# A change to a kernel

A Trainium2 kernel in Tile for eight cores. Each change is traced through the code before it is run; then its result is given, and at the end why.

## The inputs

From the reference program:

~~~python
D_MODEL = 1024
BATCH = 1
SEQ = 1024
DEPTH = 1
DEC_BATCH = 1
DEC_SEQ = 256
PAST_LEN = 128
D_PLE = 256
D_CONV = D_MODEL // 2
D_RWKV = D_MODEL // 2
HEAD_SIZE = 64
N_HEADS = D_RWKV // HEAD_SIZE
LORA_W = 64
LORA_A = 64
LORA_G = 128
D_FF = 11 * D_MODEL // 4
NORM_EPS = 1e-6
GN_EPS = HEAD_SIZE * 1e-5
IN_SIZES = (D_CONV, D_CONV, D_CONV, D_RWKV, D_RWKV, D_RWKV,
            LORA_W + LORA_A, LORA_W + LORA_A, LORA_G, D_MODEL, D_MODEL)
IN_COLS = sum(IN_SIZES)
kernel_name = 'hybrid_bidir_conv_rwkv7_encoder'
_drawn_inputs = setup_float32
def setup_float32(seed: int = 0) -> dict:
    key = jax.random.key(0)
    ks = iter(jax.random.split(key, 48))
    L = DEPTH
    def nrm(shape, scale):
        return scale * jax.random.normal(next(ks), shape, jnp.float32)
    def gain(shape):
        return 1.0 + nrm(shape, 0.05)
    return {
        'x_prompt': nrm((BATCH, SEQ, D_MODEL), 1.0),
        'x_sample': nrm((DEC_BATCH, DEC_SEQ, D_MODEL), 1.0),
        'p_prompt': nrm((DEPTH, BATCH, SEQ, D_PLE), 1.0),
        'p_sample': nrm((DEPTH, DEC_BATCH, DEC_SEQ, D_PLE), 1.0),
        'norm_mix_pre': gain((L, D_MODEL)),
        'norm_mix_post': gain((L, D_MODEL)),
        'norm_ffn_pre': gain((L, D_MODEL)),
        'norm_ffn_post': gain((L, D_MODEL)),
        'norm_ple_post': gain((L, D_MODEL)),
        'w_in': nrm((L, D_MODEL, IN_COLS), D_MODEL ** -0.5),
        'conv_w': nrm((L, 3, D_CONV), 3 ** -0.5),
        'conv_b': nrm((L, D_CONV), 0.02),
        'w_branch_a': nrm((L, D_CONV, D_MODEL), D_CONV ** -0.5),
        'shift_mu': jax.random.uniform(next(ks), (L, 2, LORA_W + LORA_A), jnp.float32, 0.2, 0.8),
        'decay_w0': -3.0 + nrm((L, 2, D_RWKV), 1.5),
        'decay_w2': nrm((L, 2, LORA_W, D_RWKV), 0.1),
        'iclr_a0': nrm((L, 2, D_RWKV), 0.5),
        'iclr_a2': nrm((L, 2, LORA_A, D_RWKV), LORA_A ** -0.5),
        'gate_g2': nrm((L, LORA_G, D_RWKV), LORA_G ** -0.5),
        'k_k': 0.85 + nrm((L, D_RWKV), 0.05),
        'k_a': 1.0 + nrm((L, D_RWKV), 0.05),
        'r_k': nrm((L, N_HEADS, HEAD_SIZE), 0.1),
        'gn_w': gain((L, D_RWKV)),
        'gn_b': nrm((L, D_RWKV), 0.02),
        'w_branch_b': nrm((L, D_RWKV, D_MODEL), D_RWKV ** -0.5),
        'w_out': nrm((L, D_MODEL, D_MODEL), D_MODEL ** -0.5),
        'w_up': nrm((L, D_MODEL, 2 * D_FF), D_MODEL ** -0.5),
        'ffn_conv_w': nrm((L, 3, 2 * D_FF), 3 ** -0.5),
        'ffn_conv_b': nrm((L, 2 * D_FF), 0.02),
        'w_down': nrm((L, D_FF, D_MODEL), D_FF ** -0.5),
        'w_ple': nrm((L, D_PLE, D_MODEL), D_PLE ** -0.5),
        'w_ple_gate': nrm((L, D_MODEL, D_MODEL), D_MODEL ** -0.5),
    }
def setup_float32(seed=0):
    import zlib
    import numpy as np
    out = dict(_drawn_inputs(seed))
    spreads = {}
    factors = {'conv_b': 4.466,
     'decay_w2': 3.699,
     'k_k': 3.633,
     'k_a': 3.395,
     'gn_w': 3.322,
     'gn_b': 8.0,
     'ffn_conv_b': 3.845}
    for name, (base, spread) in spreads.items():
        noise = np.random.default_rng([zlib.crc32(name.encode()), seed]).standard_normal(out[name].shape)
        drawn = base * np.exp(spread * noise) if base else spread * noise
        out[name] = __import__('jax').numpy.asarray(drawn.astype(out[name].dtype))
    for name, factor in factors.items():
        out[name] = (out[name] * factor).astype(out[name].dtype)
    return out
def setup_inputs():
    return {k: jnp.asarray(v).astype(jnp.bfloat16) for k, v in setup_float32(0).items()}
~~~

## The kernel

This version passes the check below. Parts that the changes do not touch are left out, as marked.

~~~python
import contextlib
import math
import ml_dtypes
import numpy as np
import concourse.bass as bass
from concourse import mybir
from concourse.replica_groups import CoreAddress, get_dma_mask_from_physical, logical_to_physical_core_id
BF = mybir.dt.bfloat16
F32 = mybir.dt.float32
I32 = mybir.dt.int32
ACT = mybir.ActivationFunctionType
ALU = mybir.AluOpType
AX = mybir.AxisListType
P = 128
KO = 8
CDEC = math.exp(-0.5)
UW = 1288
NL = 166
LH = 168
NF = 164
def input_shard_spec():
    h8 = ("core_a", "core_b", "hbm")
# ... lines 23 to 42 left out
    def put(name, a):
        nonlocal off
        a = np.asarray(a, dtype=np.float32).reshape(128, -1)
        cols[name] = (off, off + a.shape[1])
        parts.append(a)
        off += a.shape[1]
# ... lines 49 to 73 left out
def _mask_table():
    m = np.ones((8, 40, 1), dtype=np.float32)
    m[0, 0:2] = 0
    m[7, 2:4] = 0
    m[0, 4:6] = 0
    m[7, 38:40] = 0
    return m.reshape(8 * 40, 1).astype(ml_dtypes.bfloat16)
def kernel(tc, ins, outs):
    nc = tc.nc
    V, S, G, T, SY = nc.vector, nc.scalar, nc.gpsimd, nc.tensor, nc.sync
# ... lines 84 to 86 left out
    CW = ctab.shape[1]
    pid_s = nc.sync.partition_id()
    RG = [list(range(8))]
    def preload(name):
        tc.keep_in_program_order(S.preload_act_table_set(name))
    def tt(eng, out, a, b, op):
        return eng.tensor_tensor(out, a, b, op)
    def rsqrt_newton(pool, out, x, shape, tag, iters=2):
        y = pool.tile(shape, F32, name=f"nwy_{tag}", tag=f"nwy{shape[-1]}", bufs=2)
        t = pool.tile(shape, F32, name=f"nwt_{tag}", tag=f"nwt{shape[-1]}", bufs=2)
        V.tensor_scalar(y[:].bitcast(I32), x.bitcast(I32), 1, None, ALU.logical_shift_right)
        V.tensor_scalar(y[:].bitcast(I32), y[:].bitcast(I32), -1.0, float(0x5F3759DF), ALU.mult, ALU.add)
        for it in range(iters):
            V.scalar_tensor_tensor(t[:], x, -0.5, y[:], ALU.mult, ALU.mult)
            tt(V, t[:], t[:], y[:], ALU.mult)
            dst = out if it == iters - 1 else y[:]
            V.scalar_tensor_tensor(dst, t[:], 1.5, y[:], ALU.add, ALU.mult)
    with (
        tc.sbuf_pool(name="pers", bufs=1) as pp,
        tc.sbuf_pool(name="wts", bufs=1) as wp,
        tc.psum_pool(name="ps", bufs=1) as psp,
        contextlib.ExitStack() as ctx,
    ):
        cyc = [0]
        def psw(shape, dt=F32):
            return psp.tile(shape, dt, name="psw", tag="w", bufs=5)
        def psd(shape, dt=F32):
            return psp.tile(shape, dt, name="psd", tag="d", bufs=3)
        def psx(shape, dt=F32):
            cyc[0] += 1
            return psw(shape, dt) if cyc[0] % 8 < 5 else psd(shape, dt)
        ct = pp.tile([P, CW], BF, name="ct")
        def cc(name):
            a, b = ccol[name]
            return ct[:, a:b]
        ident = cc("ident")
        u_own = pp.tile([P, KO, LH], BF, name="u_own")
        yb = pp.tile([P, 4, NL], BF, name="yb", tag="yb")
        tg = pp.tile([P, 16, NL], BF, name="tg")
        ma = pp.tile([P, KO, NL], BF, name="ma")
        xe = pp.tile([P, KO, LH], BF, name="xe")
        xo = xe[:, :, 1:167]
        pT = pp.tile([P, 2, NF], BF, name="pT")
        vec = pp.tile([P, 58], F32, name="vec")
        fcv = pp.tile([P, 4, 44], F32, name="fcv")
        send = pp.tile([P, 8, NL], BF, name="send")
        recv = pp.tile([P, 8, NL], BF, name="recv")
        bcon = pp.tile([P, 4], F32, name="bcon")
        V.memset(bcon[:, 0:1], 1e-6)
        V.memset(bcon[:, 1:2], -0.5)
        G.memset(send[:], 0.0)
        WB = 5
        wq = []
        def wblk(src3, parts=P, pool=None, tag="wblk", bufs=WB, after=None):
            t = (pool or wp).tile([P, 4096], BF, name="wblk", tag=tag, bufs=bufs)
            a, b = src3.shape[1], src3.shape[2]
            if after is not None:
                S.copy(t[0:1, 0:1], after)
            v = t[0:parts, 0:a * b].rearrange("p (a b) -> p a b", a=a)
            nc.sync.dma_start(out=v, in_=src3)
            return v
        w_in = ins["w_in"][0]
        def win_cols(c0, n):
            return w_in[:, c0:c0 + n].rearrange("(ko ki) n -> ki ko n", ki=P)
        kp_cm = tc.sbuf_pool(name="wkv", bufs=1, side="left")
        kp = kp_cm.__enter__()
        ka_cm = tc.sbuf_pool(name="wkva", bufs=1, side="right")
        ka = ka_cm.__enter__()
        if True:
            uT = kp.tile([P, KO, 1280], BF, name="uT", tag="U20")
            xab = kp.tile([P, 2, 1024], BF, name="xab", tag="X0")
            xa, xb = xab[:, 0, :], xab[0:40, 1, :]
            mk = ka.tile([40, 1], BF, name="mk")
# ... lines 160 to 168 left out
            v1 = ka.tile([64, P], BF, name="v1")
            nc.scalar.dma_start(out=v1[0:8, :], in_=ins["norm_mix_pre"][0].rearrange("(r c) -> r c", c=P))
            nc.scalar.dma_start(out=v1[56:58, :], in_=ins["shift_mu"][0])
            wA = kp.tile([P, KO, 576], BF, name="wA", tag="W10")
            nc.scalar.dma_start(out=wA[:, :, 192:576], in_=win_cols(3072, 384))
            nc.scalar.dma_start(out=ct[:, P:], in_=cdram[:, P:])
            preload("natural_log_exp_and_others")
            xs = kp.tile([P, 10, 1024], BF, name="xs", tag="B20")
            for i in range(10):
                src = ins["x_prompt"][0, 128 * i:128 * (i + 1), :] if i < 8 else ins["x_sample"][0, 128 * (i - 8):128 * (i - 7), :]
                nc.sync.dma_start(out=xs[:, i, :], in_=src)
                if i == 1:
# ... lines 181 to 189 left out
            hb = kp.tile([P, 5, 64], BF, name="hb")
            for q, nm in enumerate(("k_k", "k_a", "r_k", "gn_w", "gn_b")):
                src = ins[nm][0:1, 0, :] if nm == "r_k" else ins[nm][0:1, :]
                nc.sync.dma_start(out=hb[:, q, :], in_=src.to_broadcast([P, 64]))
            wl2 = ka.tile([P, 2, P], BF, name="wl2")
            brow = ka.tile([P, 2, 2, 64], BF, name="brow")
# ... lines 196 to 201 left out
            g2 = ka.tile([P, 64], BF, name="g2")
            nc.sync.dma_start(out=g2[:], in_=ins["gate_g2"][0])
            v2 = ka.tile([44, 4, P], BF, name="v2")
            nc.sync.dma_start(out=v2[:, 0:3, :], in_=ins["ffn_conv_w"][0].rearrange("t (r c) -> r t c", c=P))
            nc.sync.dma_start(out=v2[:, 3, :], in_=ins["ffn_conv_b"][0].rearrange("(r c) -> r c", c=P))
            pv = psd([P, 64], BF)
            T.transpose(pv[:, 0:58], v1[0:58, :], ident[0:58, 0:58])
            V.tensor_copy(vec[:], pv[:, 0:58])
            V.tensor_scalar(xb, xb, mk[:, 0:1], None, ALU.mult)
            xgs = kp.tile([P, 2, KO, LH], BF, name="xgs", tag="X1")
            xg, sqo = xgs[:, 0], xgs[:, 1]
            gpre = vec[:, 0:8].unsqueeze(2)
            pt = psd([P, KO, P], BF)
            for ko in range(KO):
                T.transpose(pt[:, ko, :], xa[:, ko * P:(ko + 1) * P], ident)
            pt2 = psd([P, KO, 40], BF)
            for ko in range(KO):
                T.transpose(pt2[:, ko, :], xb[:, ko * P:(ko + 1) * P], ident[0:40, 0:40])
            S.copy(xe[:, :, 2:130], pt[:])
            S.copy(xe[:, :, 0:2], pt2[:, :, 0:2])
            S.copy(xe[:, :, 130:168], pt2[:, :, 2:40])
            for h in range(2):
# ... lines 224 to 229 left out
            omu = kp.tile([P, 2], F32, name="omu")
# ... lines 231 to 235 left out
            rso = ka.tile([P, LH], F32, name="rso")
            S.activation(rso[:], ps[:], ACT.Ln, bias=bcon[:, 0:1], scale=1.0 / 1024)
            S.activation(rso[:], rso[:], ACT.Exp, scale=-0.5)
            zn = ka.tile([P, 3, LH], F32, name="zn", tag="th", bufs=2)
            tt(V, zn[:], zps[:], rso[:].unsqueeze(1).to_broadcast([P, 3, LH]), ALU.mult)
            zs = ka.tile([P, 3, NF], BF, name="zs")
            zq = ka.tile([P, 2, NF], F32, name="zq", tag="th", bufs=2)
# ... lines 243 to 249 left out
            zr = ka.tile([P, 8, 3, NF], BF, name="zr")
# ... lines 251 to 257 left out
            ss = kp.tile([P, 10], F32, name="ss")
            rs = kp.tile([P, 10], F32, name="rs")
            rkv = kp.tile([P, 10, 3, 64], BF, name="rkv")
# ... lines 261 to 263 left out
            sig = ka.tile([P, 10, 2, 2, 64], BF, name="sig")
            kkr = ka.tile([P, 10, 64], BF, name="kkr")
            kka = ka.tile([P, 10, 64], BF, name="kka")
            k1 = ka.tile([P, 10, 64], BF, name="k1")
            sq = ka.tile([P, 10, 64], F32, name="sq", tag="sq")
            bv = kp.tile([P, 10, 64], BF, name="bv")
            s10 = ka.tile([P, 10], F32, name="s10")
            rk10 = ka.tile([P, 10], F32, name="rk10")
            b10 = kp.tile([P, 10], F32, name="b10")
            nb = ka.tile([P, 10, 2, 64], BF, name="nb")
            kd = ka.tile([P, 10, 2, 64], BF, name="kd")
            nkk = ka.tile([P, 10, 64], BF, name="nkk")
            asig = sig[:, :, :, 1, :]
            eR = kp.tile([P, 4, 10, 2, 64], BF, name="eR", tag="Z")
            PQKR = ka.tile([P, 4, 10, 2, 64], BF, name="PQKR")
            Q2 = kp.tile([P, 10, 2, 64], BF, name="Q2")
            K2 = kp.tile([P, 10, 2, 64], BF, name="K2")
            X = [kp.tile([P, 2, 10, P], BF, name=f"X{q}", tag=f"X{q}") for q in range(2)]
            TT = kp.tile([P, 10, 4, P], BF, name="TT", tag="W10")
            GM = kp.tile([P, 2, 10, 4, P], BF, name="GM", tag="B20")
            def hbc(q, a, b):
                return hb[:, q, :].unsqueeze(1).to_broadcast([P, b - a, 64])
            def p_rkv(i2s):
                pss = []
                for i2 in i2s:
                    for i in (2 * i2, 2 * i2 + 1):
                        junk = ka.tile([P, 1024], BF, name="junk", tag="junk", bufs=1)
# ... lines 291 to 302 left out
                ms2 = ka.tile([P, b - a], F32, name="ms2", tag="ms2", bufs=2)
# ... lines 304 to 307 left out
            def zl(i, d):
                if i < 8:
                    return zr[:, i, d, 0:128]
                return zsm[:, d, 4 * (i - 8):4 * (i - 7), :].rearrange("p a b -> p (a b)")
            def p_lora(i2s):
                for i2 in i2s:
                    ps = psw([P, 2, 2, 128])
                    for h in range(2):
                        for d in range(2):
                            T.matmul(ps[:, h, d, :], zl(2 * i2 + h, d), wl2[:, d, :], start=True, stop=False)
                            T.matmul(ps[:, h, d, :], cc("ones"), brow[:, d, :, :].rearrange("p a b -> p (a b)"), start=False, stop=True)
                    th = ka.tile([P, 512], F32, name="th", tag="th", bufs=2)
                    S.activation(th[:], ps[:].rearrange("p a b c -> p (a b c)"), ACT.Tanh, scale=0.5)
                    V.tensor_scalar(sig[:, 2 * i2:2 * i2 + 2].rearrange("p i d a n -> p (i d a n)"),
                                    th[:], 0.5, 0.5, ALU.mult, ALU.add)
            def p_kk(a, b):
                n = b - a
                kr = kkr[:, a:b, :]
                tt(V, kr, k_[:, a:b], hbc(0, a, b), ALU.mult)
                tt(V, sq[:, a:b, :], kr, kr, ALU.mult)
                V.tensor_reduce(s10[:, a:b], sq[:, a:b, :], AX.X, ALU.add)
                V.tensor_scalar(s10[:, a:b], s10[:, a:b], 1e-24, None, ALU.max)
                rsqrt_newton(ka, rk10[:, a:b], s10[:, a:b], [P, n], f"kk{a}", iters=3)
                tt(V, kr, kr, rk10[:, a:b].unsqueeze(2).to_broadcast([P, n, 64]), ALU.mult)
                V.tensor_scalar(nkk[:, a:b, :], kr, -1.0, None, ALU.mult)
                tt(V, kka[:, a:b, :], k_[:, a:b], hbc(1, a, b), ALU.mult)
                tt(V, k1[:, a:b, :], k_[:, a:b], kka[:, a:b, :], ALU.subtract)
            def p_dec(a, b):
                for i0 in range(a, b, 4):
                    n = min(4, b - i0)
                    for q, (nm, sc) in enumerate((("tri_i", -CDEC), ("tri_x", -CDEC), ("tri_s", -CDEC))):
                        ps = psw([P, 4, 2, 64])
                        for d in range(2):
                            T.matmul(ps[:, 0:n, d, :], cc(nm + str(d)), sig[:, i0:i0 + n, d, 0, :], start=True, stop=True)
                        dst = eR[:, q, i0:i0 + n].rearrange("p i d n -> p (i d n)")
                        srcp = ps[:, 0:n].rearrange("p i d n -> p (i d n)")
                        S.activation(dst, srcp, ACT.Exp, scale=sc)
                        if q == 0:
                            S.activation(eR[:, 3, i0:i0 + n].rearrange("p i d n -> p (i d n)"), srcp, ACT.Exp, scale=CDEC)
            def p_prod(a, b):
                for d in range(2):
                    tt(V, nb[:, a:b, d, :], nkk[:, a:b], asig[:, a:b, d, :], ALU.mult)
                    tt(V, PQKR[:, 0, a:b, d, :], nb[:, a:b, d, :], eR[:, 3, a:b, d, :], ALU.mult)
                    tt(V, kd[:, a:b, d, :], kka[:, a:b], asig[:, a:b, d, :], ALU.mult)
                    tt(V, kd[:, a:b, d, :], kd[:, a:b, d, :], k1[:, a:b], ALU.add)
                    tt(V, PQKR[:, 1, a:b, d, :], kd[:, a:b, d, :], eR[:, 3, a:b, d, :], ALU.mult)
                    tt(V, PQKR[:, 2, a:b, d, :], kkr[:, a:b], eR[:, 1, a:b, d, :], ALU.mult)
                    tt(V, PQKR[:, 3, a:b, d, :], r_[:, a:b], eR[:, 0, a:b, d, :], ALU.mult)
            def p_tt(a, b):
                for c2 in range(a // 2, b // 2):
                    pt = psw([P, 2, 4, P], BF)
                    for h in range(2):
                        for q in range(4):
                            T.transpose(pt[:, h, q, :], PQKR[:, q, 2 * c2 + h].rearrange("p d n -> p (d n)"), ident)
                    S.copy(TT[:, 2 * c2:2 * c2 + 2], pt[:])
# ... lines 363 to 375 left out
            zsm = ka.tile([P, 3, 8, 32], BF, name="zsm")
# ... lines 377 to 404 left out
            pa_ = ka.tile([P, 256], BF, name="pa_")
            pb_ = ka.tile([32, 256], BF, name="pb_")
# ... lines 407 to 418 left out
            def f_conv(j):
# ... lines 420 to 423 left out
                hs = kp.tile([P, LH], F32, name="hs", tag="hs", bufs=2)
                cv = kp.tile([P, LH], F32, name="cv", tag="cv", bufs=2)
                tm = kp.tile([P, NL], F32, name="tm", tag="tm", bufs=2)
                S.copy(hs[:], ps[:, 0, :])
                tt(V, cv[:], ps[:, 2, :], hs[:], ALU.mult)
                S.activation(tm[:], cv[:, 1:167], ACT.Identity, bias=vec[:, 52 + j:53 + j], scale=vec[:, 44 + j:45 + j])
                V.scalar_tensor_tensor(tm[:], cv[:, 0:166], vec[:, 40 + j:41 + j], tm[:], ALU.mult, ALU.add)
                V.scalar_tensor_tensor(tm[:], cv[:, 2:168], vec[:, 48 + j:49 + j], tm[:], ALU.mult, ALU.add)
                tt(V, yb[:, j, :], ps[:, 1, 1:167], tm[:], ALU.mult)
            def f_gate(o0):
                while len(wg) < 4 and len(wg) * 4 < o0 + 3:
                    wg.append(wblk(win_cols(3456 + 512 * len(wg), 512), after=zs[0:1, 2, 0:1] if len(wg) < 2 else None))
                no = min(3, 16 - o0)
                ps = psd([P, 3, NL])
                for o in range(o0, o0 + no):
                    for ko in range(KO):
                        T.matmul(ps[:, o - o0, :], wg[o // 4][:, ko, 128 * (o % 4):128 * (o % 4) + 128], u_own[:, ko, 1:167], start=ko == 0, stop=ko == KO - 1)
                S.activation(tg[:, o0:o0 + no, :], ps[:, 0:no, :], ACT.Tanh, scale=0.5)
            def f_ba(o0):
                if not wa:
                    wa.append(wblk(ins["w_branch_a"][0].rearrange("(ko ki) n -> ki ko n", ki=P)))
                no = min(3, 8 - o0)
                ps = psd([P, 3, NL])
                for o in range(o0, o0 + no):
                    for ko in range(4):
                        T.matmul(ps[:, o - o0, :], wa[0][:, ko, 128 * o:128 * o + 128], yb[:, ko, :], start=ko == 0, stop=ko == 3)
                V.scalar_tensor_tensor(ma[:, o0:o0 + no, :], tg[:, o0:o0 + no, :], 1.0, ps[:, 0:no, :], ALU.add, ALU.mult)
            fills = [lambda j=j: f_conv(j) for j in range(4)] + [lambda o=o: f_gate(o) for o in range(0, 16, 3)] + [lambda o=o: f_ba(o) for o in range(0, 8, 3)]
            for d in range(2):
                G.tensor_copy(X[0][:, d, :, 0:64], PQKR[:, 2, :, d, :])
            for c in range(4, 10):
                p_gram(c)
            for d in range(2):
                tt(G, Q2[:, :, d, :], nb[:, :, d, :], eR[:, 2, :, d, :], ALU.mult)
                tt(G, K2[:, :, d, :], kd[:, :, d, :], eR[:, 2, :, d, :], ALU.mult)
            gt = kp.tile([P, 10, 64], BF, name="gt")
            for a, b in ((0, 8), (8, 10)):
                ps = psw([P, 8, 64])
                for i in range(a, b):
                    T.matmul(ps[:, i - a, :], zl(i, 2), g2[:], start=True, stop=True)
                S.copy(gt[:, a:b, :], ps[:, 0:b - a, :])
            rk = ka.tile([P, 10, 64], BF, name="rk", tag="junk", bufs=1)
            rkf = ka.tile([P, 10, 64], F32, name="rkf", tag="sq")
            tt(G, rk[:], r_, k_, ALU.mult)
            tt(G, rkf[:], rk[:], hbc(2, 0, 10), ALU.mult)
            V.tensor_reduce(b10[:], rkf[:], AX.X, ALU.add)
            tt(G, bv[:], v_, b10[:].unsqueeze(2).to_broadcast([P, 10, 64]), ALU.mult)
            tt(G, bv[:], bv[:], hbc(4, 0, 10), ALU.add)
            tt(G, bv[:], bv[:], gt[:], ALU.mult)
            tt(G, gt[:], gt[:], hbc(3, 0, 10), ALU.mult)
            wmd = kp.tile([P, 10, 2], F32, name="wmd")
            ps = psw([P, 10, 2])
            def step_of(c, d):
                if d == 0:
                    return c
                return 7 - c if c < 8 else 17 - c
            for d in range(2):
                for c in range(10):
                    T.matmul(ps[64 * d:64 * d + 64, step_of(c, d), :], sig[:, c, d, 0, :], cc("ind" + str(d)), start=True, stop=True)
            S.activation(wmd[:], ps[:], ACT.Exp, scale=-CDEC)
            AA = kp.tile([P, 4, 2, 10, P], BF, name="AA", tag="U20")
            Ab = [AA[:, q] for q in range(2)]
            ATb = [AA[:, 2 + q] for q in range(2)]
            cgs = ((0, 4), (4, 4), (8, 2))
            for d in range(2):
                sl = slice(64 * d, 64 * d + 64)
                for c0, n in cgs:
                    ps = psw([P, 4, P])
                    for c in range(c0, c0 + n):
                        T.matmul(ps[:, c - c0, :], TT[sl, c, 2, :], TT[sl, c, 0, :], start=True, stop=True)
                    tt(V, Ab[0][:, d, c0:c0 + n, :], ps[:, 0:n, :], cc("maskA" + str(d)).unsqueeze(1).to_broadcast([P, n, P]), ALU.mult)
            for d in range(2):
                for a, b in ((0, 8), (8, 10)):
                    ps = psw([P, 8, 64])
                    for c in range(a, b):
                        T.matmul(ps[:, c - a, :], GM[:, d, c, 2, :], v_[:, c, :], start=True, stop=True)
                    S.copy(X[0][:, d, a:b, 64:128], ps[:, 0:b - a, :])
            ka_cm.__exit__(None, None, None)
            wup = ctx.enter_context(tc.sbuf_pool(name="wup", bufs=1, side="right", reuse_waits="tile"))
            for j in range(7):
                Xi, Xo = X[j % 2], X[(j + 1) % 2]
                Ai, Ao = Ab[j % 2], Ab[(j + 1) % 2]
                ATo = ATb[j % 2]
                def AT(d, c):
                    return GM[:, d, c, 0, :] if j == 0 else ATb[(j + 1) % 2][:, d, c, :]
                for d in range(2):
                    for c0, n in cgs:
                        px = psw([P, 4, P])
                        for c in range(c0, c0 + n):
                            T.matmul(px[:, c - c0, :], AT(d, c), Xi[:, d, c, :], start=True, stop=True)
                        tt(V, Xo[:, d, c0:c0 + n, :], px[:, 0:n, :], Xi[:, d, c0:c0 + n, :], ALU.add)
                        if j < 6:
                            pa = psw([P, 4, P])
                            for c in range(c0, c0 + n):
                                T.matmul(pa[:, c - c0, :], Ai[:, d, c, :], AT(d, c), start=True, stop=True)
                            S.copy(ATo[:, d, c0:c0 + n, :], pa[:, 0:n, :])
                        if j < 5:
                            pa = psw([P, 4, P])
                            for c in range(c0, c0 + n):
                                T.matmul(pa[:, c - c0, :], AT(d, c), Ai[:, d, c, :], start=True, stop=True)
                            if d * 3 + c0 // 4 not in (1, 5):
                                S.copy(Ao[:, d, c0:c0 + n, :], pa[:, 0:n, :])
                            else:
                                V.tensor_copy(Ao[:, d, c0:c0 + n, :], pa[:, 0:n, :])
            XF = X[1]
            zpo = kp.tile([P, 5, 640], F32, name="zpo", tag="Z")
            Mbd = zpo[:, 0, :].bitcast(BF).rearrange("p (j k) -> p j k", k=P)
            Re = zpo[:, 1, :].bitcast(BF).rearrange("p (j k) -> p j k", k=P)
            Nw = zpo[:, 2, :].rearrange("p (j k) -> p j k", k=64)
            dg = zpo[:, 3, :].rearrange("p (j k) -> p j k", k=64)
            y2a = zpo[:, 4, :].rearrange("p (j k) -> p j k", k=64)
            G.memset(Mbd[:], 0.0)
            tt(G, dg[:], cc("id64").unsqueeze(1).to_broadcast([P, 10, 64]), wmd[:, :, 1:2].to_broadcast([P, 10, 64]), ALU.mult)
            def p_mn(a, b):
                ps = psw([P, 8, 64])
                pn = psw([P, 8, 64])
                for d in range(2):
                    pd = slice(64 * d, 64 * d + 64)
                    for c in range(a, b):
                        j = step_of(c, d) - a
                        T.matmul(ps[pd, j, :], XF[:, d, c, 0:64], Q2[:, c, d, :], start=True, stop=True)
                        T.matmul(pn[pd, j, :], K2[:, c, d, :], v_[:, c, :], start=True, stop=False)
                        T.matmul(pn[pd, j, :], Q2[:, c, d, :], XF[:, d, c, 64:128], start=False, stop=True)
                    tt(V, Mbd[pd, a:b, 64 * d:64 * d + 64], ps[pd, 0:b - a, :], dg[pd, a:b, :], ALU.add)
                m = b - a - 1
                tt(V, Nw[:, a:b - 1, :], pn[:, 0:m, :], wmd[:, a + 1:b, 0:1].to_broadcast([P, m, 64]), ALU.mult)
            Sst = kp.tile([P, 10, 64], BF, name="Sst")
            Sall = kp.tile([P, 10, 64], BF, name="Sall")
            G.memset(Sall[:], 0.0)
            preload("natural_log_exp_and_others")
            def p_scan(a, b):
                for j in range(a, b - 1):
                    if j == a:
                        V.tensor_copy(Sst[:, j + 1, :], Nw[:, j, :])
                    else:
                        ps = psw([P, 64])
                        T.matmul(ps[:], Mbd[:, j, :], Sst[:, j, :], start=True, stop=True)
                        V.scalar_tensor_tensor(Sst[:, j + 1, :], ps[:], wmd[:, j + 1, 0:1], Nw[:, j, :], ALU.mult, ALU.add)
                    cb = a + b - 1 - (j + 1)
                    S.copy(Sall[0:64, j + 1, :], Sst[0:64, j + 1, :])
                    G.tensor_copy(Sall[64:128, cb, :], Sst[64:128, j + 1, :])
            def p_re(c0, n):
                ps = psw([P, 4, P])
                for c in range(c0, c0 + n):
                    T.matmul(ps[:, c - c0, :], ident, TT[:, c, 3, :], start=c == c0, stop=False)
                    for d in range(2):
                        T.matmul(ps[64 * d:64 * d + 64, c - c0, :], XF[:, d, c, 0:64], GM[:, d, c, 1, :], start=False, stop=c == c0 + n - 1)
                S.copy(Re[:, c0:c0 + n, :], ps[:, 0:n, :])
            p_mn(0, 8)
            p_scan(0, 8)
            p_re(0, 4)
            p_re(4, 4)
            yoall = kp.tile([P, 30, 64], BF, name="yoall", tag="X0")
            for a, b in ((0, 8), (8, 10)):
                if a == 8:
                    p_mn(8, 10)
                    p_scan(8, 10)
                    p_re(8, 2)
                n = b - a
                ps = psw([P, 8, 64])
                for c in range(a, b):
                    o = ps[:, c - a, :]
                    T.matmul(o, GM[:, 0, c, 3, :], v_[:, c, :], start=c == a, stop=False)
                    T.matmul(o, GM[:, 1, c, 3, :], v_[:, c, :], start=False, stop=False)
                    T.matmul(o, GM[:, 0, c, 1, :], XF[:, 0, c, 64:128], start=False, stop=False)
                    T.matmul(o, GM[:, 1, c, 1, :], XF[:, 1, c, 64:128], start=False, stop=False)
                for c in range(a, b):
                    T.matmul(ps[:, c - a, :], Re[:, c, :], Sall[:, c, :], start=False, stop=c == b - 1)
                mu = kp.tile([P, 8], F32, name="mu", tag="mu", bufs=2)
                m2 = kp.tile([P, 8], F32, name="m2", tag="m2", bufs=2)
                va = kp.tile([P, 8], F32, name="va", tag="va", bufs=2)
                rv = kp.tile([P, 8], F32, name="rv", tag="rv", bufs=2)
                psn = ps[:, 0:n, :]
                y2 = y2a[:, a:b, :]
                S.activation(y2, psn, ACT.Square)
                V.tensor_reduce(mu[:, 0:n], psn, AX.X, ALU.add)
                V.tensor_scalar(mu[:, 0:n], mu[:, 0:n], 1.0 / 64, None, ALU.mult)
                tt(V, m2[:, 0:n], mu[:, 0:n], mu[:, 0:n], ALU.mult)
                V.tensor_reduce(va[:, 0:n], y2, AX.X, ALU.add)
                V.scalar_tensor_tensor(va[:, 0:n], va[:, 0:n], 1.0 / 64, m2[:, 0:n], ALU.mult, ALU.subtract)
                V.tensor_scalar(va[:, 0:n], va[:, 0:n], 0.0, 64e-5, ALU.max, ALU.add)
                S.activation(rv[:, 0:n], va[:, 0:n], ACT.Ln)
                S.activation(rv[:, 0:n], rv[:, 0:n], ACT.Exp, scale=-0.5)
                V.scalar_tensor_tensor(m2[:, 0:n], mu[:, 0:n], -1.0, rv[:, 0:n], ALU.mult, ALU.mult)
                yn = yoall[:, 20 + a:20 + b, :]
                nv = 5 if n == 8 else 0
                if nv:
                    tt(V, y2[:, 0:nv, :], ps[:, 0:nv, :], mu[:, 0:nv].unsqueeze(2).to_broadcast([P, nv, 64]), ALU.subtract)
                    tt(V, yn[:, 0:nv, :], y2[:, 0:nv, :], rv[:, 0:nv].unsqueeze(2).to_broadcast([P, nv, 64]), ALU.mult)
                for c in range(nv, n):
                    S.activation(yn[:, c, :], ps[:, c, :], ACT.Identity, bias=m2[:, c:c + 1], scale=rv[:, c:c + 1])
                yo = yoall[:, 2 * a:2 * b, :].rearrange("p (c two) n -> p c two n", two=2)
                tt(V, yn[:, 0:n, :], yn[:, 0:n, :], gt[:, a:b, :], ALU.mult)
                tt(V, yo[:, 0:n, :, :], yn[:, 0:n, :].unsqueeze(2).to_broadcast([P, n, 2, 64]), bv[:, a:b, :].unsqueeze(2).to_broadcast([P, n, 2, 64]), ALU.add)
                po = psw([P, 8, P], BF)
                for c in range(n):
                    T.transpose(po[:, c, :], yo[:, c, :, :].rearrange("p a n -> p (a n)"), ident)
                if n == 8:
                    S.copy(send[:, 0:4, 1:129], po[:, 0:4, :])
                    V.tensor_copy(send[:, 4:8, 1:129], po[:, 4:8, :])
                    V.tensor_copy(send[:, 1:8, 0:1], po[:, 0:7, 127:128])
                    V.tensor_copy(send[:, 0:7, 129:130], po[:, 1:8, 0:1])
                else:
                    pf = po[:, 0:2, :].rearrange("p c (q t) -> p (c q) t", t=32)
                    V.tensor_copy(send[:, :, 133:165], pf)
                    V.tensor_copy(send[:, 1:8, 132:133], pf[:, 0:7, 31:32])
                    V.tensor_copy(send[:, 0:7, 165:166], pf[:, 1:8, 0:1])
            for f in fills:
                f()
        kp_cm.__exit__(None, None, None)
        wbv = wblk(ins["w_branch_b"][0].rearrange("(ko ki) n -> ki ko n", ki=P))
        wo = [wblk(ins["w_out"][0][:, 512 * q:512 * q + 512].rearrange("(ko ki) n -> ki ko n", ki=P)) for q in range(2)]
        wu = []
        for q in range(5):
            t = wup.tile([P, 2, KO, 256], BF, name="wu", tag="wu", bufs=5)
            for g in range(2):
                c0 = 2816 * g + 256 * q
                nc.sync.dma_start(out=t[:, g], in_=ins["w_up"][0][:, c0:c0 + 256].rearrange("(ko ki) n -> ki ko n", ki=P))
            wu.append(t)
        with tc.collective(replica_groups=RG, shared_outs=[recv[:]], sems=1) as cx:
            (rsem,) = cx.sems
            inc = cx.remote_dma_broadcast_einops(recv[:], send[:], remote_sem=rsem, rearrange="R p S f -> S p R f")
            cx.wait_inc(rsem, inc, acquire=[recv[:]], expected_ns=3000)
        with tc.sbuf_pool(name="post", bufs=1, side="left", reuse_waits="tile") as fp:
            mg = fp.tile([P, KO, NL], BF, name="mg")
            recv2 = pp.tile([P, 4, NL], BF, name="recv2", tag="yb")
            rv4 = recv[:].rearrange("p (q two) f -> p q two f", two=2)
            V.tensor_copy(recv2[0:64], rv4[0:64, :, 0, :])
            V.tensor_copy(recv2[64:128], rv4[64:128, :, 1, :])
            for q in range(5, 11):
                if q < 9:
                    if q % 2:
                        t2 = fp.tile([P, 2, 2, KO, 256], BF, name="wu2", tag="big", bufs=2)
# ... lines 657 to 659 left out
                else:
                    t = wup.tile([P, 2, KO, 256], BF, name="wu", tag="wu", bufs=5)
                for g in range(2):
                    c0 = 2816 * g + 256 * q
                    nc.sync.dma_start(out=t[:, g], in_=ins["w_up"][0][:, c0:c0 + 256].rearrange("(ko ki) n -> ki ko n", ki=P))
                wu.append(t)
            for o0 in range(0, 8, 3):
                no = min(3, 8 - o0)
# ... lines 668 to 672 left out
                tt(V, mg[:, o0:o0 + no, :], mg[:, o0:o0 + no, :], ma[:, o0:o0 + no, :], ALU.add)
            def expn(out, in_, scale=1.0 / 1024):
                S.activation(out, in_, ACT.Ln, bias=bcon[0:out.shape[0], 0:1], scale=scale)
                S.activation(out, out, ACT.Exp, scale=-0.5)
            x1 = fp.tile([P, KO, NL], F32, name="x1")
            mm = fp.tile([P, KO, NL], F32, name="mm")
            sqs = fp.tile([P, 3, KO, NL], BF, name="sqs")
            sxx = fp.tile([P, NL], F32, name="sxx")
            u2 = fp.tile([P, KO, NL], BF, name="u2")
            sqx = u2
            for h in range(2):
                S.activation(sqx[:, 4 * h:4 * h + 4, :], xo[:, 4 * h:4 * h + 4, :], ACT.Square)
            ps = psx([P, NL])
            for ko in range(KO):
                T.matmul(ps[:], cc("ones"), sqx[:, ko, :], start=ko == 0, stop=ko == KO - 1)
            S.copy(sxx[:], ps[:])
            sums = psx([P, 3, NL])
            for o0 in range(0, 8, 3):
                no = min(3, 8 - o0)
                osl = slice(o0, o0 + no)
                ps = psx([P, 3, NL])
                for o in range(o0, o0 + no):
                    for k in range(KO):
                        T.matmul(ps[:, o - o0, :], wo[o // 4][:, k, 128 * (o % 4):128 * (o % 4) + 128], mg[:, k, :], start=k == 0, stop=k == KO - 1)
                S.activation(sqs[:, 0, osl, :], ps[:, 0:no, :], ACT.Square, scale=0.5)
                for o in range(o0, o0 + no):
                    V.tensor_scalar(mm[:, o, :], ps[:, o - o0, :], vec[:, 8 + o:9 + o], 0.5, ALU.mult, ALU.mult)
                S.activation(sqs[:, 2, osl, :], mm[:, osl, :], ACT.Square)
                tt(V, sqs[:, 1, osl, :], mm[:, osl, :], xo[:, osl, :], ALU.mult)
                for o in range(o0, o0 + no):
                    for q in (0, 2, 1):
                        T.matmul(sums[:, q, :], cc("ones"), sqs[:, q, o, :], start=o == 0 and q == 0, stop=o == KO - 1 and q == 1)
            rr = fp.tile([P, NL], F32, name="rr")
            rr2 = fp.tile([P, NL], F32, name="rr2")
            t2 = fp.tile([P, NL], F32, name="t2")
# ... lines 708 to 711 left out
            V.scalar_tensor_tensor(t2[:], t2[:], 1.0, sxx[:], ALU.mult, ALU.add)
            V.tensor_scalar(t2[:], t2[:], 0.0, None, ALU.max)
            expn(rr2[:], t2[:])
            for q in range(4):
                e = V if q < 3 else G
                ksl = slice(2 * q, 2 * q + 2)
                tt(e, mm[:, ksl, :], mm[:, ksl, :], rr[:].unsqueeze(1).to_broadcast([P, 2, NL]), ALU.mult)
# ... lines 719 to 722 left out
            def kq(q):
                return {}
            hid = fp.tile([P, 22, NF], BF, name="hid")
# ... lines 726 to 730 left out
            for j in range(22):
# ... lines 732 to 736 left out
                for g in range(2):
                    cj = 22 * g + j
                    t = fp.tile([P, NF], F32, name=f"h{g}", tag=f"h{g}", bufs=3)
# ... lines 740 to 743 left out
                ge = fp.tile([P, NF], F32, name="ge", tag="ge", bufs=3)
# ... lines 745 to 747 left out
            ev = fp.tile([P, 8, 1024], BF, name="ev", tag="big", bufs=2)
            evs = fp.tile([P, 8, 256], BF, name="evs", tag="big", bufs=2)
            s32 = fp.tile([P, P], F32, name="s32")
# ... lines 751 to 753 left out
            gpl = fp.tile([P, 1280], BF, name="gpl")
# ... lines 755 to 774 left out
            x2b = fp.tile([P, KO, P], BF, name="x2b")
            x2s = fp.tile([P, 2, 4, 32], BF, name="x2s")
# ... lines 777 to 783 left out
            pw = fp.tile([P, 1280], BF, name="pw")
# ... lines 785 to 802 left out
            tq = fp.tile([P, 1280], BF, name="tq")
            tu = fp.tile([P, 1280], BF, name="tu")
            fin = fp.tile([P, 1280], BF, name="fin")
            jk = fp.tile([P, 512], BF, name="jk")
            sa = fp.tile([P, 4], F32, name="sa")
            st = fp.tile([P, 2], F32, name="st")
            r3 = fp.tile([P, 2], F32, name="r3")
# ... lines 810 to 825 left out
            with tc.collective(replica_groups=RG, shared_outs=[ev[:], evs[:]], sems=5) as cx:
                def send(parts):
                    for arm in tc.SwitchCoreId([mybir.EngineType.Pool]):
                        node = int(arm) // 128
# ... lines 830 to 869 left out
~~~

## The check

Each version is built for the chip and then run in the instruction-level simulator with its race detector on. The run must end, and the outputs must be finite and agree with the reference within bounds. A version can fail by a data race, a semaphore race, a deadlock, NaN or inf, wrong values, a read of memory that it has not written, or a refusal by the build. The simulator fills memory that was never written with NaN and refuses most reads of bytes that still belong to an earlier tile. Tile gives a tile its slot at its first write; tiles of one tag take their slots in the order in which the code first writes them, while other ready work may be reordered; a deadlock over slots is found when the kernel is built.

## Change 1, to the kernel above

~~~diff
--- before.py
+++ after.py
@@ -134,6 +134,7 @@
         bcon = pp.tile([P, 4], F32, name="bcon")
         V.memset(bcon[:, 0:1], 1e-6)
         V.memset(bcon[:, 1:2], -0.5)
+        V.memset(bcon[:, 2:3], 64e-5)
         G.memset(send[:], 0.0)
         WB = 5
         wq = []
@@ -509,6 +510,12 @@
                 for d in range(2):
                     for c0, n in cgs:
                         px = psw([P, 4, P])
+                        if j == 6 and c0 == 4:
+                            for c in range(c0, c0 + n):
+                                T.matmul(px[:, c - c0, :], AT(d, c), Xi[:, d, c, :], start=c == c0, stop=False)
+                            T.matmul(px[:, 0:n, :], ident, Xi[:, d, c0:c0 + n, :], start=False, stop=True)
+                            S.copy(Xo[:, d, c0:c0 + n, :], px[:, 0:n, :])
+                            continue
                         for c in range(c0, c0 + n):
                             T.matmul(px[:, c - c0, :], AT(d, c), Xi[:, d, c, :], start=True, stop=True)
                         tt(V, Xo[:, d, c0:c0 + n, :], px[:, 0:n, :], Xi[:, d, c0:c0 + n, :], ALU.add)
@@ -526,42 +533,45 @@
                             else:
                                 V.tensor_copy(Ao[:, d, c0:c0 + n, :], pa[:, 0:n, :])
             XF = X[1]
+            for f in fills:
+                f()
             zpo = kp.tile([P, 5, 640], F32, name="zpo", tag="Z")
             Mbd = zpo[:, 0, :].bitcast(BF).rearrange("p (j k) -> p j k", k=P)
             Re = zpo[:, 1, :].bitcast(BF).rearrange("p (j k) -> p j k", k=P)
-            Nw = zpo[:, 2, :].rearrange("p (j k) -> p j k", k=64)
+            yt = zpo[:, 2, :].rearrange("p (j k) -> p j k", k=64)
+            Nw = zpo[:, 4, :].rearrange("p (j k) -> p j k", k=64)
             dg = zpo[:, 3, :].rearrange("p (j k) -> p j k", k=64)
-            y2a = zpo[:, 4, :].rearrange("p (j k) -> p j k", k=64)
+            Sst = kp.tile([P, 10, 64], BF, name="Sst")
+            yo = kp.tile([P, 10, 64], BF, name="yo", tag="X0")
+            st6 = kp.tile([P, 10, 6], F32, name="st6")
+            mv = kp.tile([P, 10, 2], F32, name="mv")
+            rv = kp.tile([P, 10], F32, name="rv")
             G.memset(Mbd[:], 0.0)
             tt(G, dg[:], cc("id64").unsqueeze(1).to_broadcast([P, 10, 64]), wmd[:, :, 1:2].to_broadcast([P, 10, 64]), ALU.mult)
-            def p_mn(a, b):
-                ps = psw([P, 8, 64])
-                pn = psw([P, 8, 64])
+            preload("natural_log_exp_and_others")
+            def p_m(pm, a, b):
                 for d in range(2):
                     pd = slice(64 * d, 64 * d + 64)
-                    for c in range(a, b):
-                        j = step_of(c, d) - a
-                        T.matmul(ps[pd, j, :], XF[:, d, c, 0:64], Q2[:, c, d, :], start=True, stop=True)
+                    for j in range(a, b):
+                        c = j if d == 0 else 7 - j
+                        T.matmul(pm[pd, j, :], XF[:, d, c, 0:64], Q2[:, c, d, :], start=True, stop=True)
+                for d in range(2):
+                    pd = slice(64 * d, 64 * d + 64)
+                    tt(V, Mbd[pd, a:b, 64 * d:64 * d + 64], pm[pd, a:b, :], dg[pd, a:b, :], ALU.add)
+            pm = psw([P, 8, 64])
+            pn = psw([P, 8, 64])
+            psc = psw([P, 8, 64])
+            with tc.high_priority():
+                for j in range(8):
+                    for d in range(2):
+                        pd = slice(64 * d, 64 * d + 64)
+                        c = (j if j < 7 else 8) if d == 0 else (7 - j if j < 7 else 9)
                         T.matmul(pn[pd, j, :], K2[:, c, d, :], v_[:, c, :], start=True, stop=False)
                         T.matmul(pn[pd, j, :], Q2[:, c, d, :], XF[:, d, c, 64:128], start=False, stop=True)
-                    tt(V, Mbd[pd, a:b, 64 * d:64 * d + 64], ps[pd, 0:b - a, :], dg[pd, a:b, :], ALU.add)
-                m = b - a - 1
-                tt(V, Nw[:, a:b - 1, :], pn[:, 0:m, :], wmd[:, a + 1:b, 0:1].to_broadcast([P, m, 64]), ALU.mult)
-            Sst = kp.tile([P, 10, 64], BF, name="Sst")
-            Sall = kp.tile([P, 10, 64], BF, name="Sall")
-            G.memset(Sall[:], 0.0)
-            preload("natural_log_exp_and_others")
-            def p_scan(a, b):
-                for j in range(a, b - 1):
-                    if j == a:
-                        V.tensor_copy(Sst[:, j + 1, :], Nw[:, j, :])
-                    else:
-                        ps = psw([P, 64])
-                        T.matmul(ps[:], Mbd[:, j, :], Sst[:, j, :], start=True, stop=True)
-                        V.scalar_tensor_tensor(Sst[:, j + 1, :], ps[:], wmd[:, j + 1, 0:1], Nw[:, j, :], ALU.mult, ALU.add)
-                    cb = a + b - 1 - (j + 1)
-                    S.copy(Sall[0:64, j + 1, :], Sst[0:64, j + 1, :])
-                    G.tensor_copy(Sall[64:128, cb, :], Sst[64:128, j + 1, :])
+                    if j == 0:
+                        p_m(pm, 1, 4)
+                    S.activation((Sst[:, 1, :], Sst[:, 9, :])[j == 7] if j in (0, 7) else Nw[:, j, :], pn[:, j, :], ACT.Copy, scale=wmd[:, j + 1 if j < 7 else 9, 0:1])
+                p_m(pm, 4, 7)
             def p_re(c0, n):
                 ps = psw([P, 4, P])
                 for c in range(c0, c0 + n):
@@ -569,67 +579,67 @@
                     for d in range(2):
                         T.matmul(ps[64 * d:64 * d + 64, c - c0, :], XF[:, d, c, 0:64], GM[:, d, c, 1, :], start=False, stop=c == c0 + n - 1)
                 S.copy(Re[:, c0:c0 + n, :], ps[:, 0:n, :])
-            p_mn(0, 8)
-            p_scan(0, 8)
-            p_re(0, 4)
-            p_re(4, 4)
-            yoall = kp.tile([P, 30, 64], BF, name="yoall", tag="X0")
-            for a, b in ((0, 8), (8, 10)):
-                if a == 8:
-                    p_mn(8, 10)
-                    p_scan(8, 10)
-                    p_re(8, 2)
-                n = b - a
-                ps = psw([P, 8, 64])
-                for c in range(a, b):
-                    o = ps[:, c - a, :]
-                    T.matmul(o, GM[:, 0, c, 3, :], v_[:, c, :], start=c == a, stop=False)
+            groups = ((8, 9), (2, 3, 4, 5), (0, 1, 6, 7))
+            pout = []
+            def p_out1(cs):
+                ps = psd([P, 4, 64])
+                pout.append(ps)
+                for i, c in enumerate(cs):
+                    o = ps[:, i, :]
+                    T.matmul(o, GM[:, 0, c, 3, :], v_[:, c, :], start=i == 0, stop=False)
                     T.matmul(o, GM[:, 1, c, 3, :], v_[:, c, :], start=False, stop=False)
                     T.matmul(o, GM[:, 0, c, 1, :], XF[:, 0, c, 64:128], start=False, stop=False)
                     T.matmul(o, GM[:, 1, c, 1, :], XF[:, 1, c, 64:128], start=False, stop=False)
-                for c in range(a, b):
-                    T.matmul(ps[:, c - a, :], Re[:, c, :], Sall[:, c, :], start=False, stop=c == b - 1)
-                mu = kp.tile([P, 8], F32, name="mu", tag="mu", bufs=2)
-                m2 = kp.tile([P, 8], F32, name="m2", tag="m2", bufs=2)
-                va = kp.tile([P, 8], F32, name="va", tag="va", bufs=2)
-                rv = kp.tile([P, 8], F32, name="rv", tag="rv", bufs=2)
-                psn = ps[:, 0:n, :]
-                y2 = y2a[:, a:b, :]
-                S.activation(y2, psn, ACT.Square)
-                V.tensor_reduce(mu[:, 0:n], psn, AX.X, ALU.add)
-                V.tensor_scalar(mu[:, 0:n], mu[:, 0:n], 1.0 / 64, None, ALU.mult)
-                tt(V, m2[:, 0:n], mu[:, 0:n], mu[:, 0:n], ALU.mult)
-                V.tensor_reduce(va[:, 0:n], y2, AX.X, ALU.add)
-                V.scalar_tensor_tensor(va[:, 0:n], va[:, 0:n], 1.0 / 64, m2[:, 0:n], ALU.mult, ALU.subtract)
-                V.tensor_scalar(va[:, 0:n], va[:, 0:n], 0.0, 64e-5, ALU.max, ALU.add)
-                S.activation(rv[:, 0:n], va[:, 0:n], ACT.Ln)
-                S.activation(rv[:, 0:n], rv[:, 0:n], ACT.Exp, scale=-0.5)
-                V.scalar_tensor_tensor(m2[:, 0:n], mu[:, 0:n], -1.0, rv[:, 0:n], ALU.mult, ALU.mult)
-                yn = yoall[:, 20 + a:20 + b, :]
-                nv = 5 if n == 8 else 0
-                if nv:
-                    tt(V, y2[:, 0:nv, :], ps[:, 0:nv, :], mu[:, 0:nv].unsqueeze(2).to_broadcast([P, nv, 64]), ALU.subtract)
-                    tt(V, yn[:, 0:nv, :], y2[:, 0:nv, :], rv[:, 0:nv].unsqueeze(2).to_broadcast([P, nv, 64]), ALU.mult)
-                for c in range(nv, n):
-                    S.activation(yn[:, c, :], ps[:, c, :], ACT.Identity, bias=m2[:, c:c + 1], scale=rv[:, c:c + 1])
-                yo = yoall[:, 2 * a:2 * b, :].rearrange("p (c two) n -> p c two n", two=2)
-                tt(V, yn[:, 0:n, :], yn[:, 0:n, :], gt[:, a:b, :], ALU.mult)
-                tt(V, yo[:, 0:n, :, :], yn[:, 0:n, :].unsqueeze(2).to_broadcast([P, n, 2, 64]), bv[:, a:b, :].unsqueeze(2).to_broadcast([P, n, 2, 64]), ALU.add)
-                po = psw([P, 8, P], BF)
-                for c in range(n):
-                    T.transpose(po[:, c, :], yo[:, c, :, :].rearrange("p a n -> p (a n)"), ident)
-                if n == 8:
-                    S.copy(send[:, 0:4, 1:129], po[:, 0:4, :])
-                    V.tensor_copy(send[:, 4:8, 1:129], po[:, 4:8, :])
-                    V.tensor_copy(send[:, 1:8, 0:1], po[:, 0:7, 127:128])
-                    V.tensor_copy(send[:, 0:7, 129:130], po[:, 1:8, 0:1])
-                else:
+            p_re(8, 2)
+            p_re(0, 4)
+            p_re(4, 4)
+            for cs in groups:
+                p_out1(cs)
+            with tc.high_priority():
+                for j in range(1, 7):
+                    T.matmul(psc[:, j, :], Mbd[:, j, :], Sst[:, j, :], start=True, stop=True)
+                    V.scalar_tensor_tensor(Sst[:, j + 1, :], psc[:, j, :], wmd[:, j + 1, 0:1], Nw[:, j, :], ALU.mult, ALU.add)
+            def p_out2(cs, ps):
+                n = len(cs)
+                for i, c in enumerate(cs):
+                    jf, jb = (c, 7 - c) if c < 8 else ((9, None) if c == 9 else (None, 9))
+                    if jf:
+                        T.matmul(ps[:, i, :], Re[0:64, c, :], Sst[0:64, jf, :], start=False, stop=i == n - 1 and not jb)
+                    if jb:
+                        T.matmul(ps[:, i, :], Re[64:128, c, :], Sst[64:128, jb, :], start=False, stop=i == n - 1)
+                for i, c in enumerate(cs):
+                    V.bn_stats(out=st6[:, c, :], in_=ps[:, i, :])
+                for i, c in enumerate(cs):
+                    V.bn_aggr(out=mv[:, c, :], in_=st6[:, c, :])
+                for i0, i1 in ((0, 2), (2, 4)) if cs[0] == 0 else ((0, n),):
+                    c0, c1 = cs[i0], cs[i1 - 1] + 1
+                    S.activation(rv[:, c0:c1], mv[:, c0:c1, 1], ACT.Ln, bias=bcon[:, 2:3])
+                    S.activation(rv[:, c0:c1], rv[:, c0:c1], ACT.Exp, scale=-0.5)
+                for i, c in enumerate(cs):
+                    V.scalar_tensor_tensor(yt[:, c, :], ps[:, i, :], mv[:, c, 0:1], gt[:, c, :], ALU.subtract, ALU.mult)
+                po = psw([P, 4, P], BF)
+                for i, c in enumerate(cs):
+                    V.scalar_tensor_tensor(yo[:, c, :], yt[:, c, :], rv[:, c:c + 1], bv[:, c, :], ALU.mult, ALU.add)
+                    for h in range(2):
+                        T.transpose(po[64 * h:64 * h + 64, i, :], yo[:, c, :], ident)
+                if cs[0] == 8:
                     pf = po[:, 0:2, :].rearrange("p c (q t) -> p (c q) t", t=32)
                     V.tensor_copy(send[:, :, 133:165], pf)
                     V.tensor_copy(send[:, 1:8, 132:133], pf[:, 0:7, 31:32])
                     V.tensor_copy(send[:, 0:7, 165:166], pf[:, 1:8, 0:1])
-            for f in fills:
-                f()
+                elif cs[0] == 2:
+                    S.copy(send[:, 2:6, 1:129], po[:])
+                    V.tensor_copy(send[:, 3:7, 0:1], po[:, :, 127:128])
+                    V.tensor_copy(send[:, 1:5, 129:130], po[:, :, 0:1])
+                else:
+                    S.copy(send[:, 0:2, 1:129], po[:, 0:2, :])
+                    V.tensor_copy(send[:, 6:8, 1:129], po[:, 2:4, :])
+                    S.copy(send[:, 1:3, 0:1], po[:, 0:2, 127:128])
+                    S.copy(send[:, 0:1, 129:130], po[:, 1:2, 0:1])
+                    V.tensor_copy(send[:, 7:8, 0:1], po[:, 2:3, 127:128])
+                    V.tensor_copy(send[:, 5:7, 129:130], po[:, 2:4, 0:1])
+            for cs, ps in zip(groups, pout):
+                p_out2(cs, ps)
         kp_cm.__exit__(None, None, None)
         wbv = wblk(ins["w_branch_b"][0].rearrange("(ko ki) n -> ki ko n", ki=P))
         wo = [wblk(ins["w_out"][0][:, 512 * q:512 * q + 512].rearrange("(ko ki) n -> ki ko n", ki=P)) for q in range(2)]
~~~

### Trace

1. Hunks in order.
- `bcon[:, 2:3]` is set to 64e-5.
- For `j == 6 and c0 == 4`, the four X products and an `ident` matmul accumulate in `px`; `S.copy` evacuates, then `continue`.
- `fills` move ahead of `zpo` (tags "d", wblk, hs/cv/tm).
- In `zpo`, `yt` takes row 2 and `Nw` row 4. `yo` takes tag "X0"; `Sst`, `st6`, `mv`, `rv` are kp tiles. `Sall`, `yoall` and the old statistics tiles go.
- `p_mn`/`p_scan` become `pn`, `pm`, `psc` (tag "w"), with `S.activation(..., ACT.Copy, scale=wmd...)`.
- Outputs become three `psd` tiles, filled by `p_out1` and finished by `p_out2` with 64-row matmuls. `bn_stats`/`bn_aggr` follow, then half transposes into `po` and send copies in three groups.

2. X hunk: is the accumulation seeded rightly? With c = 4, `start=True` clears the bits of the whole 2 KiB bank and writes columns 0:128. Products c = 5, 6, 7 use `start=False` on clear bits and overwrite. `ident` with `Xi[:, d, 4:8, :]` then adds 512 columns, exactly one bank. The value is px + Xi, as before. Besides the ordinary products and add, which the branch replaces, `continue` skips only blocks guarded by `j < 6` and `j < 5`, which are dead at j = 6.

3. Moved fills: does a slot cycle arise? Fill tiles of tag "d" precede the three `pout` tiles in first-write order, and each fill tile ends with its own readers. The three `pout` tiles then fill the three slots, and nothing else takes "d" before `p_out2`. `f_conv` is partly left out. The fills still come after `ka_cm.__exit__`, as before, and write `yb`, `tg`, `ma`, which are read only later.

4. Tag "w", five slots. First writes run: `pn`, `pm`, `p_re` three times, `psc`, then the `po` tiles. `psc` is sixth and needs any one release. `pn` is released after the j = 7 activation and `pm` after the second `p_m`; neither waits on `psc`. No cycle.

5. Tags and unwritten bytes. `yo` in "X0" follows X[0]; the last X reader is j = 6, where Xi = X[0], and XF is X[1]. `Mbd` is zeroed by `G.memset`; blocks 1:4 and 4:7 are written, and the scan reads 1..6. `Nw` is written at j = 1..6 and read there. `Sst` gets 1 (j = 0), 9 (j = 7) and 2..7 (scan); readers use 1..7 and 9. All bytes have a writer.

6. Indices of the recurrence. At j = 0 the chunks are 0 and 7, with scale `wmd[:, 1, 0:1]`. At j = 3 they are 3 and 4, scale 4. At j = 7 they are 8 and 9, scale 9, going to `Sst[:, 9, :]`. The old code gave step 8 + 0 the same chunks and scale. Each `pn` half runs start then stop back to back, and the next start clears only bits, so data of earlier j survive. ScalarE reading `pn[:, j, :]` while TensorE writes j + 1 is a same-bank pair of two engines, which Tile serializes. A [P, 1] scale operand is legal on ScalarE; the Trainium skill does not name a restriction for Copy.

7. `p_out2` selection. c = 0 gives jf = 0 (skipped) and jb = 7. c = 7 gives jf = 7 with stop, since `not jb` holds for jb = 0. c = 5 has jf = 5 and jb = 2 with stop. c = 8 uses jb = 9, c = 9 uses jf = 9 with stop. Zero initial states are skipped properly, so the sums are right arithmetically.

8. Which array rows do these matmuls use? `T.matmul(ps[:, i, :], Re[0:64, c, :], Sst[0:64, jf, :], ...)` has 64 contraction rows starting at partition 0. The next, `T.matmul(ps[:, i, :], Re[64:128, c, :], Sst[64:128, jb, :], ...)`, starts at partition 64. These are two row tiles, and both write the same 128 partitions and same columns of one bank. For group (8, 9), c = 8 runs on the upper rows and then c = 9 on the lower, again in one `ps`. For (2, 3, 4, 5) all eight matmuls alternate.

9. Does anything order them? The Trainium skill's PSUM page states that different row tiles may not access one bank at the same time and that software must synchronize; measured cases raised the collision error or, at 1–2 columns, gave silently wrong sums. Here each writes 64 columns. The TensorE page says matmuls of distinct row groups run concurrently, starts about 4 ns apart, so program order does not separate them. Tile gives two TensorE instructions queue order only, which is enough except across row tiles. Within c = 2, between the jf matmul and the jb matmul, no other engine's instruction intervenes, and both operands are already in `Sst` by the end of the scan. The removed form avoided this: `Re[:, c, :]` with `Sall[:, c, :]` contracted all 128 rows in one matmul. The visible `TT[sl, ...]` products also take 64 rows, but each d has its own `psw` tile.

10. Remaining places. `bn_stats` output of 6 and `bn_aggr` output of 2 match `st6` and `mv`; column 1 plus `bcon[:, 2:3]` replaces variance plus 64e-5. The Trainium skill does not say the layout of the pair. (ps − mean)·gt, then ·rv + bv, equals the old expression, each with one PSUM operand. The rv slices are 8:10, 2:6, 0:2 and 6:8.

11. Half transposes write `po[0:64]` and `po[64:128]` from full 128-row input: column tiles, permitted in one bank. Send borders: column 0 gets chunks 3..6, then 1, 2, 7; column 129 gets 1..4, then 0, 5, 6. All seven of each are covered. ScalarE and VectorE both reading `po` are serialized by bank.

12. Weighing: slots, indices, seeds and borders close. What remains is the pair of row tiles accumulating into one bank with nothing but queue order, present in all three output groups on every schedule. A PSUM bank conflict is forecast to be reported. The doubt is whether the race detector treats two TensorE writes that way, since the sums would be right if they ran strictly one after another.

Verdict before the run: it fails with a data race (chance of passing: 36 in 100).

### Result

The version failed with a data race.

~~~text
concourse.bass_interp.WorkerRaceCondition: Worker process crashed during simulation: 1 (exit code 1), 2 (exit code 1), 3 (exit code 1), 4 (exit code 1), 5 (exit code 1), 6 (exit code 1), 7 (exit code 1), 8 (exit code 1)
Worker 1 raised bass_rust.PsumBankConflict: PSUM bank conflict (core 0): PE WRITE(psd_2064) and the earlier PE WRITE(psd_2064) both use PSUM bank 1, partitions 0-31, and nothing orders them: the earlier instruction is PE instruction #2324 and engine PE is only synchronized with PE instructions through #2304. PSUM collision: two Tensor Engine matmuls from different row tiles (stationary operands at SBUF partitions 0 and 64, tiling mode 64x128) write the same PSUM bank quadrant (partitions 0-127 and 0-127) without ordering. The PE array runs different row tiles of one tiling mode concurrently; o [cut]
Prior Instruction I-2130 :  PE Matmult out=[dt.float32@psd_2064_set:[[256, 128], [1, 64]]] in=[dt.bfloat16@Sst_1952_set+128:[[640, 64], [1, 64]], dt.bfloat16@zpo_1951_set+1536:[[6400, 64], [1, 128]]] start_tensor_calc=False stop_tensor_calc=False tile_size=(64, 128) tile_position=(0, 0) ldweights=False  update:S[PE_88]+=2 layer=timed_kernel
Current Instruction I-2131 :  PE Matmult out=[dt.float32@psd_2064_set:[[256, 128], [1, 64]]] in=[dt.bfloat16@Sst_1952_set+41280:[[640, 64], [1, 64]], dt.bfloat16@zpo_1951_set+411136:[[6400, 64], [1, 128]]] start_tensor_calc=False stop_tensor_calc=False tile_size=(64, 128) tile_position=(64, 0) ldweights=False  layer=timed_kernel
Prior Instruction Traceback:
File "kernel.py", line 642, in kernel
p_out2(cs, ps)
File "kernel.py", line 607, in p_out2
T.matmul(ps[:, i, :], Re[0:64, c, :], Sst[0:64, jf, :], start=False, stop=i == n - 1 and not jb)
~~~

## Trying a fix

Steps 8 and 9 found this fault. I-2130 is the `jf` matmul on rows 0 to 63, I-2131 the `jb` matmul on rows 64 to 127; both write `psd_2064`, bank 1, unordered. One 128-row matmul per chunk is needed, so both states must share a column.

~~~diff
--- before.py
+++ after.py
@@ -543,5 +543,8 @@
             dg = zpo[:, 3, :].rearrange("p (j k) -> p j k", k=64)
             Sst = kp.tile([P, 10, 64], BF, name="Sst")
-            yo = kp.tile([P, 10, 64], BF, name="yo", tag="X0")
+            yz = kp.tile([P, 20, 64], BF, name="yz", tag="X0")
+            yo = yz[:, 0:10, :]
+            Sall = yz[:, 10:20, :]
+            G.memset(Sall, 0.0)
             st6 = kp.tile([P, 10, 6], F32, name="st6")
             mv = kp.tile([P, 10, 2], F32, name="mv")
@@ -600,12 +603,12 @@
                     T.matmul(psc[:, j, :], Mbd[:, j, :], Sst[:, j, :], start=True, stop=True)
                     V.scalar_tensor_tensor(Sst[:, j + 1, :], psc[:, j, :], wmd[:, j + 1, 0:1], Nw[:, j, :], ALU.mult, ALU.add)
+            for k in (9, 1, 2, 3, 4, 5, 6, 7):
+                kb = 7 - k if k < 8 else 8
+                S.copy(Sall[0:64, k, :], Sst[0:64, k, :])
+                V.tensor_copy(Sall[64:128, kb, :], Sst[64:128, k, :])
             def p_out2(cs, ps):
                 n = len(cs)
                 for i, c in enumerate(cs):
-                    jf, jb = (c, 7 - c) if c < 8 else ((9, None) if c == 9 else (None, 9))
-                    if jf:
-                        T.matmul(ps[:, i, :], Re[0:64, c, :], Sst[0:64, jf, :], start=False, stop=i == n - 1 and not jb)
-                    if jb:
-                        T.matmul(ps[:, i, :], Re[64:128, c, :], Sst[64:128, jb, :], start=False, stop=i == n - 1)
+                    T.matmul(ps[:, i, :], Re[:, c, :], Sall[:, c, :], start=False, stop=i == n - 1)
                 for i, c in enumerate(cs):
                     V.bn_stats(out=st6[:, c, :], in_=ps[:, i, :])
~~~

All ten output chunks now contract 128 rows, so no row tiles meet in these banks. `Sall` takes 1280 bytes beside `yo`: 2560 in tag "X0", whose `X[0]` needs 5120, so the slot does not grow. Eight columns are copied per half and the memset leaves zeros for chunks 0 and 8 in partitions 0 to 63, 7 and 9 in partitions 64 to 127. The remaining risk is a later fault in the statistics or half transposes that the first hid. Chance of passing: 86 in 100.

The patched version passed the check.

The run confirms the cure, though not on a chip: the row tiles are gone from the output sums. It gives up reading `Sst` directly and skipping zero states, adding a memset and sixteen half copies; the rest of the change stays. "One 128-row matmul per chunk is needed" is too strong: a separate PSUM tile for each row tile also keeps them apart. No other printed place needs mending.

## Why change 1 failed

Different row tiles may not write one PSUM bank at the same time, and software must keep them apart; so says the Trainium skill's PSUM page. Tile adds only queue order. Before the change, one 128-row matmul took both states from `Sall`. The fault is not only the simulator's: the page reports error 1004 for such pairs at 4 or more fp32 columns, and 64 are written here (this kernel was not run on a chip).

The trace in hindsight. The forecast was right. Steps 8 and 9 decided it.

Step 10 is false in "each with one PSUM operand". The first `scalar_tensor_tensor` reads `ps`; the second reads `yt`, `rv` and `bv`, all in SBUF, so it has none.

Step 12's "present in all three output groups" agrees with the code, but the message shows only c = 2. Why group (8, 9), earlier in the code, was not the one reported is not printed.

The result settles step 12's doubt: the detector does treat two TensorE writes this way. Step 3 rested partly on the left-out part of `f_conv`. Its "read only later" holds for `ma` alone if it means after the fills: `f_ba`, itself a fill, reads `yb` and `tg`. Step 10's layout of the `bn_aggr` pair was open; the patched version keeps those lines and passes.

To carry over. When matmuls contract different partition ranges, as after splitting a full-height one, compare the operands' start partitions: different row tiles of one tiling mode that write the same PSUM bank quadrant, in the same columns or not, can run at once, and the order of the TensorE queue does not keep them apart.
